# A change to a kernel

A Trainium2 kernel in raw Bass. Each change is traced through the code before it is run; then its result is given, and at the end why.

## The inputs

From the reference program:

~~~python
D_MODEL = 1024
BATCH = 1
SEQ = 512
DEPTH = 2
D_MIX = D_MODEL
D_SGU = D_MIX // 2
SGU_GROUPS = 4
SGU_GROUP_DIM = D_SGU // SGU_GROUPS
CHUNK = 128
D_ATTN = D_MIX - D_SGU
N_HEADS = 4
HEAD_DIM = D_ATTN // N_HEADS // 2
V_HEAD_DIM = 2 * HEAD_DIM
ROT_DIM = HEAD_DIM // 4
ROPE_THETA = 500000.0
Q_BLOCK = 128
D_FF = 2816
CONV_WIDTH = 3
EPS = 1e-6
D_IN = 2 * D_SGU + 3 * D_ATTN
_first_inputs = first_inputs
_narrow_inputs = first_inputs
DEPTH_2 = 1
D_RNN = D_MODEL // 2
RNN_BLOCKS = 8
RNN_BLOCK = D_RNN // RNN_BLOCKS
CONV_WIDTH_2 = 4
LRU_C = 8.0
N_HEADS_2 = 8
HEAD_DIM_2 = 64
N_KV = 2
REP = N_HEADS_2 // N_KV
D_ATT = N_HEADS_2 * HEAD_DIM_2
CMP_LEN = 32
CMP_STRIDE = 16
CMP_HIDDEN = 256
SLC_BLOCK = 64
SLC_TOPK = 16
WINDOW = 512
Q_BLOCK_2 = 64
D_FF_2 = 4 * D_MODEL
NEG = -1e30
FORCED = 1e4
_drawn_inputs = setup_inputs
def setup_inputs(seed=0):
    out = dict(first_inputs(seed))
    for name, value in second_inputs(seed + 1).items():
        if name != "x":
            out[name + "_2"] = value
    return out
def setup_inputs(seed=0):
    import zlib
    import numpy as np
    out = dict(_drawn_inputs(seed))
    spreads = {}
    factors = {'ada_b_2': 4.934,
     'conv_b_2': 7.848,
     'lru_ba_2': 64.0,
     'lru_bx_2': 24.291,
     'cmp_pos_k_2': 8.0,
     'cmp_pos_v_2': 3.628,
     'norm_rnn_out_2': 4.921,
     'norm_att_out_2': 4.714,
     'post_norm_mix_2': 3.405,
     'pre_norm_mlp_2': 3.27,
     'post_norm_mlp_2': 3.619}
    for name, (base, spread) in spreads.items():
        noise = np.random.default_rng([zlib.crc32(name.encode()), seed]).standard_normal(out[name].shape)
        drawn = base * np.exp(spread * noise) if base else spread * noise
        out[name] = __import__('jax').numpy.asarray(drawn.astype(out[name].dtype))
    for name, factor in factors.items():
        out[name] = (out[name] * factor).astype(out[name].dtype)
    return out
~~~

## The kernel

This version passes the check below. Parts that the changes do not touch are left out, as marked.

~~~python
from contextlib import ExitStack
import numpy as np
import concourse.bass as bass
from concourse import mybir
F32 = mybir.dt.float32
F32R = mybir.dt.float32r
I32 = mybir.dt.int32
ALU = mybir.AluOpType
ACT = mybir.ActivationFunctionType
AX = mybir.AxisListType
P = 128
S = 512
NT = S // P
D = 1024
DT = D // P
DEPTH = 2
HALF = D // 2
HT = HALF // P
HEADS = 4
FF = 2816
FG = FF // 256
FF2 = 4096
FG2 = FF2 // 512
EPS = 1e-6
# ... lines 25 to 32 left out
LOOK = 3
# ... lines 34 to 46 left out
FT = 2 * FF // P
# ... lines 48 to 53 left out
PI_BELOW = 3.1415925
def constants():
    ident = np.eye(P, dtype=np.float32)
# ... lines 57 to 73 left out
C_ID, C_ROT, C_CAUSAL, C_ALIBI = 0, P, 2 * P, 2 * P + S
# ... lines 75 to 80 left out
        self.kind, self.quarters, self.g0 = kind, quarters, g0
# ... lines 82 to 135 left out
class Banks:
    def __init__(self):
        self.n, self.f, self.use = [0] * 8, [0] * 8, {}
    def take(self, key, bank, quarter=None, counted=True):
        self.use[key] = (bank, self.n[bank], self.f[bank], quarter)
        self.n[bank] += 1
        if quarter is None and counted:
            self.f[bank] += 1
# ... lines 144 to 147 left out
    for hd in range(HEADS2):
# ... lines 149 to 155 left out
def bank_plan(st):
    b = Banks()
    b.ffn = {}
# ... lines 159 to 168 stand in the diff
            b.take(("vs", l, t), 3 + t, st["vs", l].g0 + 3)
        if l == 0:
            b.take("cols1", 0)
            b.take("cols2", 1)
# ... lines 173 to 193 left out
        for m in range(DT):
            b.take(("out", l, m), m % 4, st["out", l, 0].g0 + m)
        norm(("ffn", l))
        b.ffn[l] = list(b.n)
        for t in range(4):
# ... lines 199 to 206 stand in the diff
    for t in range(3):
        b.take(("kvs", t), t, st["kvs",].g0 + t)
    b.take(("vsel",), 3, st["kvs",].g0 + 3)
    b.take(("kw",), 0, st["kw",].g0)
# ... lines 211 to 229 left out
    for m in range(DT):
        b.take(("out2", m), m % 4, st["out2", 0].g0 + m)
    norm(("post_mix",))
    norm(("mlp",))
    b.ffn2 = list(b.n)
# ... lines 235 to 241 stand in the diff
    return b
def norm_plan():
    out, sq = {}, 0
    def add(e, k):
        nonlocal sq
        out[e] = (len(out), sq, k)
        sq += k
    for l in range(DEPTH):
        add(("attn", l), DT)
# ... lines 251 to 257 stand in the diff
def split_plan():
    out, k = {}, 0
    for l in range(DEPTH):
# ... lines 261 to 267 left out
def build(nc, a):
    STR = plan()
    BK = bank_plan(STR)
    NRM = norm_plan()
    SPL = split_plan()
    stripes = list(STR.values())
    by_quarter = [(st, q) for st in stripes for q in range(st.quarters)]
    with ExitStack() as ctx:
        def sb(name, shape, dt=F32, where=ctx):
            return where.enter_context(nc.sbuf_tensor(name, shape, dt))
        def sem(name):
            return ctx.enter_context(nc.semaphore(name))
# ... lines 280 to 283 left out
        n_hi = sb("n_hi", [P, DT, S], F32R)
        n_lo = sb("n_lo", [P, DT, S], F32R)
        zb = sb("zb", [P, 4096])
        zc = sb("zc", [P, 2048])
# ... lines 288 to 295 stand in the diff
        par = sb("par", [P, DEPTH, FG * 16])
        cpar = sb("cpar", [P, 17])
        small = sb("small", [P, 48])
# ... lines 299 to 310 left out
        ps = [ctx.enter_context(nc.psum_tensor(f"ps{i}", [P, S], F32)) for i in range(8)]
        full = [sem(f"full{i}") for i in range(8)]
        free = [sem(f"free{i}") for i in range(8)]
        landed = [sem(f"landed{i}") for i in range(2)]
        whi_ready, wlo_ready = sem("whi_ready"), sem("wlo_ready")
        quarter_done = sem("quarter_done")
        ada_in, ada_used = sem("ada_in"), sem("ada_used")
        consts_in, x_in, pos_in = sem("consts_in"), sem("x_in"), sem("pos_in")
        gains_in, rows_in = sem("gains_in"), sem("rows_in")
# ... lines 320 to 345 stand in the diff
                e.wait_ge(full[b], f + 1)
            else:
                e.wait_ge(quarter_done, quarter + 1)
            return ps[b]
        def emptied(e, key):
            b, n = BK[key][:2]
            e.wait_ge(free[b], n + 1)
        def freed(key):
            return free[BK[key][0]]
        def tiles(buf, k=4):
            return buf.rearrange("p (t s) -> p t s", t=k)
        ident = const[:, C_ID:C_ID + P]
# ... lines 358 to 378 left out
        def col(name, i=0, k=1):
            c = ROWS0[name][0] + i
            return cols[:, 0, c:c + k]
        nmx, lsum, rec = small[:, 0:4], small[:, 4:8], small[:, 8:12]
        vss = small[:, 12:28]
        lamd, lame, lamneg, subg = small[:, 28:32], small[:, 32:36], small[:, 36:38], small[:, 38:40]
        eps, zero1 = small[:, 40:41], small[:, 41:42]
        mxs = small[:, 44:48]
        mod = more[:, 0:ADA_T]
        gs1, gs2, pg1, pg2 = (more[:, 48 + 8 * i:56 + 8 * i] for i in range(4))
# ... lines 389 to 393 left out
        oT = xc
# ... lines 395 to 407 left out
        def ffn_h(l, f):
            return free[4 + f % 4], BK.ffn[l][4 + f % 4] + 2 * (FG - 1) + f // 4 + 1
# ... lines 410 to 413 left out
        def _(sp):
# ... lines 415 to 512 left out
            with sp.Fori(2, FG2) as j:
                sp.wait_ge(whi_ready, g0 - 4 + (j - 2) * 8)
                sp.wait_ge(wlo_ready, g0 - 4 + (j - 2) * 8)
                load_ff1(STR["ff1", 2].index % 2, j)
                sp.wait_ge(whi_ready, g0 + (j - 2) * 8)
                sp.wait_ge(wlo_ready, g0 + (j - 2) * 8)
# ... lines 519 to 525 stand in the diff
        def _(pool):
            pool.memset(ones[:, :], 1.0).then_inc(ones_set, 1)
            pool.memset(eps, EPS).then_inc(ones_set, 1)
            pool.memset(zero1, 0.0).then_inc(ones_set, 1)
            pool.memset(blkw[:, :, :, :], 0.0).then_inc(blk_zero, 1)
            pool.wait_ge(sguw_in, 16)
            pool.affine_select(out=sguw, in_=sguw, compare_op=ALU.is_ge, fill=0.0, base=0,
                               pattern=[[0, DEPTH * 4], [-1, P]], channel_multiplier=1).then_inc(sgu_masked, 1)
# ... lines 534 to 552 left out
        def _(act):
# ... lines 554 to 568 left out
            def hi(g, landed_at, used):
# ... lines 570 to 572 left out
                if used is not None:
                    act.wait_ge(quarter_done, used)
                act.activation(split_quarter(st.kind, w_hi, g % 4, q), raw_quarter(st.kind, raw[st.index % 2], q),
                               ACT.Copy).then_inc(whi_ready, 1)
            def ensure(upto):
# ... lines 578 to 598 stand in the diff
            def split_tiles(name, count, at):
                for f in range(count):
                    k = SPL[name] + f
                    split_hi(k, tb[:, k % 3, :], n_hi[:, at + f, :])
            act.wait_ge(ones_set, 3)
            def tables():
# ... lines 605 to 607 left out
                act.wait_ge(lam_dots, 1)
                act.activation(lame, lamd, ACT.Exp).then_inc(lam_exp, 1)
                act.activation(spt[:, 0:4], col("lru_lambda_2", 0, HT), ACT.Abs).then_inc(act_seq, 1)
                act.wait_ge(act_seq, 1)
                act.activation(spt[:, 4:8], spt[:, 0:4], ACT.Exp, scale=-1.0).then_inc(sp_abs, 1)
            for l in range(DEPTH):
# ... lines 614 to 623 stand in the diff
                    act.activation(u[:, t, :], filled(act, ("u", l, t))[:, :], ACT.Gelu_apprx_tanh)\
                        .then_inc(freed(("u", l, t)), 1)
                ensure(g0 + 8 + LOOK)
                if l == 0:
                    tables()
                for t in range(NT):
                    act.activation(vg[:, t, :], filled(act, ("vs", l, t))[:, :], ACT.Gelu_apprx_tanh)\
                        .then_inc(freed(("vs", l, t)), 1)
# ... lines 632 to 637 left out
                for j, name in enumerate(("q", "k")):
                    for t in range(4):
                        ensure(g0 + 8 + 4 * j + t + 1 + LOOK)
                        act.activation((qT, kT)[j][:, t, :], filled(act, (name, l, t))[:, :], ACT.Copy,
                                       scale=0.125 if j == 0 else 1.0).then_inc(freed((name, l, t)), 1)
# ... lines 643 to 647 left out
                for n in range(ATT_STEPS):
# ... lines 649 to 656 left out
                    if 0 <= n - 2 < 16:
# ... lines 658 to 660 left out
                        if uv >= 2:
                            act.wait_ge(pv_done, uv - 1)
                        act.activation(pT[v % 2][:, 0:(i + 1) * P], t_[:, 0:(i + 1) * P], ACT.Copy)\
                            .then_inc(freed(("T", l, v)), 1)
# ... lines 665 to 680 stand in the diff
                def up_steps(j, first, run_ahead):
                    act.wait_ge(par_ready, 1 + l * FG + j + 1)
                    if not first:
                        act.wait_ge(lo_ready, SPL["act", l] + 2 * j)
                    for i in range(2):
                        for t in (2 * i, 2 * i + 1):
                            run_ahead(t)
                            act.wait_ge(quarter_done, STR["up", l, 0].g0 + t + 1 if first else gq + t + 1 + 8 * (j - 1))
                            act.activation(rb[t], ps[t][:, :], ACT.Identity, bias=cpar[:, 4 * t + 3:4 * t + 4],
                                           scale=cpar[:, 4 * t + 2:4 * t + 3]).then_inc(conv_begun, 1)
# ... lines 691 to 701 left out
                with act.Fori(1, FG) as j:
                    def run_ahead(i):
                        g = gq + i + LOOK
# ... lines 705 to 717 stand in the diff
                    .then_inc(freed(("g_rnn", t)), 1)
            for t in range(4):
                ensure(g0 + 4 + t + 1 + LOOK)
                act.activation(xc[:, t, :], filled(act, ("x_rnn", t))[:, :], ACT.Identity, bias=col("conv_b_2", t),
                               scale=col("conv_w_2", 3 * HT + t)).then_inc(xr_begun, 1)
# ... lines 723 to 733 left out
            for j in range(2):
                key, vkey = ((("kvs", 2), ("vsel",)), (("kw",), ("vwin",)))[j]
# ... lines 736 to 763 left out
            split_tiles(("rnn",), HT, 0)
            for j in range(2):
                act.wait_ge(val_ready, SPL["cmp",] + j + 1)
                if j == 1:
                    act.wait_ge(quarter_done, STR["cmp", 0].g0 + 4)
                act.activation(cb_hi[:, :, :], cval[j], ACT.Copy).then_inc(hi_ready, 1)
                ensure(STR["cmp", j].g0 + 4 + LOOK)
# ... lines 771 to 777 stand in the diff
                if j == 0:
                    act.activation(kcmp, b[:, 0:62], ACT.Copy).then_inc(freed(("cout", j)), 1)
                else:
                    act.activation(vcmp[0:NCMP, :], b[0:NCMP, 0:128], ACT.Copy).then_inc(freed(("cout", j)), 1)
            def bias(hd):
                act.activation(bias_h[hd % 2], alibi, ACT.Copy, scale=SLOPES[hd])
                act.activation(bias_c[hd % 2], alibi_c, ACT.Copy, scale=SLOPES[hd]).then_inc(bias_ready, 1)
            bias(0)
            for n in range(NU + 4):
# ... lines 787 to 799 left out
                if 0 <= v < NU:
# ... lines 801 to 803 left out
                    if br == "c":
                        act.wait_ge(pv_done, 32 + before)
                        act.activation(pTc[0:NCMP, :], t_[0:NCMP, :], ACT.Copy).then_inc(freed(("T2", v)), 1)
                    else:
# ... lines 808 to 820 stand in the diff
            n0 = BK.ffn2
            gq = STR["ff1", 1].g0
            def ff1_steps(j, first, run_ahead):
                if not first:
                    act.wait_ge(lo_ready, SPL["act2",] + 4 * j)
# ... lines 826 to 838 left out
            with act.Fori(1, FG2) as j:
                def run_ahead(i):
                    g = gq + i + LOOK
# ... lines 842 to 850 stand in the diff
            chain = [0]
            def link(ins):
                chain[0] += 1
# ... lines 854 to 868 stand in the diff
                for f in range(count):
                    k = SPL[name] + f
# ... lines 871 to 883 stand in the diff
            dve.tensor_copy(cols[:, 0, 0:NROWS0], filled(dve, "cols0")[:, 0:NROWS0]).then_inc(freed("cols0"), 1)
            emptied(dve, "cols0")
            def angles():
                dve.wait_ge(lam_in, 16 * 8)
                for i in range(2):
                    ins = dve.tensor_tensor(lamp[:, 2 * i:2 * i + 2, :], lamv[:, 4 * i:4 * i + 2, :],
# ... lines 890 to 896 left out
                posf, ang, turn = zc[:, 512:1024], zc[:, 0:512], tb[:, 0, :]
                link(dve.tensor_copy(posf, zc[:, 0:512].bitcast(I32)))
                link(dve.tensor_scalar(ang, posf, const[:, C_INVF:C_INVF + 1], None, ALU.mult))
                for i in range(2):
# ... lines 901 to 907 left out
                    ins = dve.tensor_scalar(r, r, -PI_BELOW, None, ALU.max)
                ins.then_inc(ang_ready, 1)
            def parameters():
# ... lines 911 to 920 left out
                for l in range(DEPTH):
                    pv_ = par[:, l, :].rearrange("p (g j h c) -> p g j h c", g=FG, j=2, h=2)
                    for c in range(4):
                        src = cols[:, 2 + 2 * l + c // 2, FT * (c % 2):FT * (c % 2) + FT]\
# ... lines 925 to 952 left out
            for l in range(DEPTH):
# ... lines 954 to 1008 left out
                for n in range(ATT_STEPS):
# ... lines 1010 to 1017 left out
                            dve.tensor_tensor_reduce(scores[n % 2][:, m, 0:w], filled(dve, ("S", l, n, m))[:, 0:w],
                                                     causal[:, S - w:S], 1.0, LOWEST, ALU.add, ALU.max,
                                                     mxs[:, c:c + 1]).then_inc(freed(("S", l, n, m)), 1)
# ... lines 1021 to 1026 left out
                    if 0 <= v < 16:
# ... lines 1028 to 1037 left out
                        dve.scalar_tensor_tensor(probs[v % 2][:, 0:w], sc[:, 1, 0:w], rec[:, c + 1:c + 2],
                                                 probs[v % 2][:, 0:w], ALU.mult, ALU.add).then_inc(probs_ready, 1)
                    if n >= 6 and (n - 6) % 4 == 0:
                        hd = (n - 6) // 4
                        if hd < HEADS:
# ... lines 1043 to 1055 stand in the diff
                        .then_inc(freed(("out", l, m)), 1)
                for m in range(4, DT):
                    emptied(dve, ("out", l, m))
                norm_split(("ffn", l), ("ffn", l), DT, lambda f: h[:, f, :], lambda f: col("ffn_norm", l * DT + f), 0)
                n0 = BK.ffn[l]
                gq = STR["up", l, 1].g0
# ... lines 1062 to 1084 left out
                def ada_step(k):
                    dve.wait_ge(ada_in, 16 * (DT * l + 1) + 16 * k)
                    if isinstance(k, int):
                        dve.wait_ge(c_ready, 1)
                        ins = dve.tensor_scalar(ada_sum, ada_w, csilu[:, k:k + 1], None, ALU.mult)
                    else:
                        dve.wait_ge(ada_used, DT * l + k)
                        ins = dve.scalar_tensor_tensor(ada_sum, ada_w, cpar[:, 16:17], ada_sum, ALU.mult, ALU.add)
# ... lines 1093 to 1096 left out
                for first, end in ((1, DT), (DT, FG)):
                    with dve.Fori(first, end) as j:
# ... lines 1099 to 1102 left out
                        down_steps(gq + 4 + 8 * (j - 1))
                        hidden_lo(j)
                        if first == 1:
                            ada_step(j)
# ... lines 1107 to 1125 stand in the diff
                for back in (1, 2, 3):
                    ins = dve.scalar_tensor_tensor(xc[:, t, back:S], b[:, 0:S - back],
                                                   col("conv_w_2", (3 - back) * HT + t), xc[:, t, back:S],
                                                   ALU.mult, ALU.add)
                    if back < 3:
                        link(ins)
                ins.then_inc(freed(("x_rnn", t)), 1)
# ... lines 1133 to 1161 left out
            for n in range(NU + 4):
# ... lines 1163 to 1187 left out
                if 0 <= v < NU:
# ... lines 1189 to 1198 left out
                    else:
# ... lines 1200 to 1202 left out
                        dve.tensor_scalar(sc[:, 0:w], sc[:, 0:w], rec[:, v % 4:v % 4 + 1], gates[:, i, g:g + 1],
                                          ALU.mult, ALU.mult).then_inc(probs_ready, 1)
                v = n - 3
                if 0 <= v < NU and v % 18 == 17:
                    hp = v // 18
# ... lines 1208 to 1225 stand in the diff
            norm_split(("mlp",), ("mlp",), DT, lambda f: h[:, f, :], lambda f: gs2[:, f:f + 1], 0,
                       lambda f: mod[:, 24 + f:25 + f])
            dve.wait_ge(y_zero, 1)
            n0 = BK.ffn2
            gq = STR["ff1", 1].g0
# ... lines 1231 to 1250 left out
            for f in range(4, DT):
                dve.wait_ge(free[4 + f % 4], n0[4 + f % 4] + 2 * FG2)
            add_normed(("post_mlp",), pg2)
            for t in range(NT):
# ... lines 1255 to 1262 stand in the diff
                b, n = BK[key][:2]
                if n:
                    pe.wait_ge(free[b], n)
                return ps[b]
            def quarter(g):
                pe.wait_ge(whi_ready, g + 1)
                pe.wait_ge(wlo_ready, g + 1)
                return w_hi[:, g % 4, :], w_lo[:, g % 4, :]
            def product(out, l_hi, l_lo, r_hi, r_lo, start, stop):
# ... lines 1272 to 1294 stand in the diff
                    wh, wl = quarter(g0 + q)
                    for t in range(NT):
                        for k in (2 * q, 2 * q + 1):
# ... lines 1298 to 1300 left out
                    last.then_inc(quarter_done, 1)
            def tokens_narrow(key, g, width):
                wh, wl = quarter(g)
# ... lines 1304 to 1321 left out
            def turn_parameters():
                pe.wait_ge(rows_in, 16 * (4 + 4 * DEPTH))
                for i in range(1, 6):
                    key = "cols1" if i < 5 else "cols2"
# ... lines 1326 to 1331 left out
                    if i in (4, 5):
                        last.then_inc(full[b], 1)
                pe.wait_ge(sgu_masked, 1)
                for l in range(DEPTH):
                    out = bank(("wsT", l))
# ... lines 1337 to 1344 stand in the diff
                    turn_parameters()
                for j, name in enumerate(("q", "k")):
                    features([(name, l, t) for t in range(4)], STR[name, l].g0)
# ... lines 1348 to 1364 left out
                for n in range(ATT_STEPS):
# ... lines 1366 to 1380 left out
                    if 0 <= v < 16:
# ... lines 1382 to 1385 left out
                        for kt in range(i + 1):
                            last = pe.matmul(ps[6][:, i * P:(i + 1) * P], va[:, kt, hd * P:(hd + 1) * P],
                                             pT[v % 2][:, kt * P:(kt + 1) * P], start=(kt == 0), stop=(kt == i))
                        last.then_inc(pv_done, 1)
# ... lines 1390 to 1412 stand in the diff
                        pe.wait_ge(wlo_ready, g + q + 1 + turn)
                        wh, wl = w_hi[:, (g + q) % 4, :], w_lo[:, (g + q) % 4, :]
                        for m in (2 * q, 2 * q + 1):
                            pe.wait_ge(free[4 + m % 4], n0[4 + m % 4] + 2 * j + m // 4)
                            for k in range(kn):
                                c = k * 256 + (m % 2) * P
# ... lines 1419 to 1438 stand in the diff
            tokens_narrow(("vsel",), STR["kvs",].g0 + 3, P)
            features([("kw",)], STR["kw",].g0)
            tokens_narrow(("vwin",), STR["kw",].g0 + 1, P)
# ... lines 1442 to 1451 left out
            for j in range(2):
                pe.wait_ge(lo_ready, SPL["cmp",] + j + 1)
                outs = [bank(("chid", j, m)) for m in range(2)]
                g0 = STR["cmp", j].g0
                for q in range(4):
                    wh, wl = quarter(g0 + q)
# ... lines 1458 to 1479 left out
            for n in range(NU + 4):
# ... lines 1481 to 1507 left out
                if 0 <= v < NU and UNITS[v][1] != "c":
# ... lines 1509 to 1520 left out
                        last = pe.matmul(out, v2[0 if br == "s" else 1][:, kt, 64 * g:64 * g + 64],
                                         pT[PV_BEFORE[v] % 2][:, kt * P:(kt + 1) * P],
                                         start=False, stop=(br == "w" and kt == i))
# ... lines 1524 to 1531 stand in the diff
            up(STR["ff1", 0].g0, 0, SPL["mlp",])
# ... lines 1533 to 1540 stand in the diff
                    out = bank(("y", t, j))
                    for f in range(4):
                        last = pe.transpose(out[:, f * P:(f + 1) * P], h[:, 4 * j + f, t * P:(t + 1) * P], ident)
                    last.then_inc(full[BK["y", t, j][0]], 1)
# ... lines 1545 to 1563 left out
~~~

## The check

Each version is built for the chip and then run in the instruction-level simulator with its race detector on. The run must end, and the outputs must be finite and agree with the reference within bounds. A version can fail by a data race, a semaphore race, a deadlock, NaN or inf, wrong values, a read of memory that it has not written, or a refusal by the build. The simulator fills memory that was never written with NaN and refuses most reads of bytes that still belong to an earlier tile.

## Change 1, to the kernel above

~~~diff
--- before.py
+++ after.py
@@ -159,10 +159,13 @@
     for f in range(DT):
         b.take(("x", f), f)
     b.take("cols0", 0)
-    def norm(e):
-        b.take(("norm", e), 7, counted=False)
+    def norm(e, bank=7):
+        b.take(("norm", e), bank, counted=False)
+        b.take(("rstd", e), bank)
+        if e == ("final",):
+            b.take(("rstd", ("mix2",)), 2)
+    norm(("attn", 0))
     for l in range(DEPTH):
-        norm(("attn", l))
         for t in range(4):
             b.take(("u", l, t), t, st["u", l].g0 + t)
         for t in range(NT):
@@ -199,8 +202,7 @@
             b.n[t] += FG
             b.n[4 + t] += 2 * FG
         b.take(("ada", l), 0)
-    norm(("final",))
-    norm(("mix2",))
+        norm(("attn", 1) if l == 0 else ("final",), 1)
     for name in ("g_rnn", "x_rnn", "q2"):
         for t in range(4):
             b.take((name, t), t, st[name,].g0 + t)
@@ -235,7 +237,7 @@
     for t in range(4):
         b.n[t] += FG2
         b.n[4 + t] += 2 * FG2
-    norm(("post_mlp",))
+    norm(("post_mlp",), 1)
     for t in range(NT):
         for j in range(2):
             b.take(("y", t, j), 2 * (t % 2) + j)
@@ -251,7 +253,7 @@
         for h in range(HEADS):
             add(("sub", l, h), 1)
         add(("ffn", l), DT)
-    for e, k in ((("final",), DT), (("mix2",), DT), (("rnn",), HT), (("att",), HT), (("post_mix",), DT),
+    for e, k in ((("final",), 2 * DT), (("rnn",), HT), (("att",), HT), (("post_mix",), DT),
                  (("mlp",), DT), (("post_mlp",), DT)):
         add(e, k)
     return out
@@ -288,8 +290,9 @@
         zd = sb("zd", [P, 3328])
         tb = sb("tb", [P, 3, S])
         sq = sb("sq", [P, 2, S])
-        rt = sb("rt", [P, S])
-        rstd = sb("rstd", [P, S])
+        rt = sb("rt", [P, 2 * NT])
+        rstd = sb("rstd", [P, 2 * NT + 1])
+        ms = sb("ms", [P, 2 * NT])
         const = sb("const", [P, NCONST])
         ones = sb("ones", [P, P])
         cols = sb("cols", [P, 6, P])
@@ -320,26 +323,27 @@
         lam_in, sguw_in, sgub_in, cw2_in = sem("lam_in"), sem("sguw_in"), sem("sgub_in"), sem("cw2_in")
         ones_set, sgu_masked = sem("ones_set"), sem("sgu_masked")
         blk_zero, blk_in = sem("blk_zero"), sem("blk_in")
-        c_ready, mod_ready = sem("c_ready"), sem("mod_ready")
+        c_ready = sem("c_ready")
         ang_ready, rope_ready = sem("ang_ready"), sem("rope_ready")
-        lam_dots, lam_exp, lam_ready = sem("lam_dots"), sem("lam_exp"), sem("lam_ready")
+        lam_dots, lam_exp = sem("lam_dots"), sem("lam_exp")
         h_set = sem("h_set")
         sq_ready, sq_used = sem("sq_ready"), sem("sq_used")
+        means_ready = sem("means_ready")
         rstd_ready = sem("rstd_ready")
         val_ready, hi_ready, lo_ready = sem("val_ready"), sem("hi_ready"), sem("lo_ready")
         dve_seq = sem("dve_seq")
         act_seq = sem("act_seq")
         vss_ready, vroot_ready, vn_ready, qk_ready = (sem("vss_ready"), sem("vroot_ready"), sem("vn_ready"),
                                                       sem("qk_ready"))
-        max_ready, exp_ready, probs_ready, pv_done, o_ready = (sem("max_ready"), sem("exp_ready"), sem("probs_ready"),
-                                                               sem("pv_done"), sem("o_ready"))
+        max_ready, exp_ready, probs_ready, pv_done = (sem("max_ready"), sem("exp_ready"), sem("probs_ready"),
+                                                      sem("pv_done"))
         conv_begun, conv_tap, silu_done, par_ready = (sem("conv_begun"), sem("conv_tap"), sem("silu_done"),
                                                       sem("par_ready"))
         xr_begun, gate_set, decay_ready, ratio_ready, rootm_ready, rnn_ready = (
             sem("xr_begun"), sem("gate_set"), sem("decay_ready"), sem("ratio_ready"), sem("rootm_ready"),
             sem("rnn_ready"))
         sp_abs, sp_ready = sem("sp_abs"), sem("sp_ready")
-        bias_ready, y_zero, y_out, y_sent = sem("bias_ready"), sem("y_zero"), sem("y_out"), sem("y_sent")
+        bias_ready, y_zero, y_sent = sem("bias_ready"), sem("y_zero"), sem("y_sent")
         def filled(e, key):
             b, _, f, quarter = BK[key]
             if quarter is None:
@@ -519,7 +523,8 @@
                 load_ff2(STR["ff2", 1].index % 2, j - 1)
             load_ff2(room(("ff2", FG2 - 1)), FG2 - 1)
             for t in range(NT):
-                sp.wait_ge(y_out, 2 * t + 2)
+                for j in range(2):
+                    emptied(sp, ("y", t, j))
                 sp.dma_start(a["out"][0, t * P:(t + 1) * P, :], zb[:, t * D:(t + 1) * D]).then_inc(y_sent, 16)
             sp.wait_ge(y_sent, 16 * NT)
         @block.gpsimd
@@ -578,21 +583,23 @@
                 for g in range(ahead[0], min(upto, len(by_quarter))):
                     hi(g, landed_value(by_quarter[g][0]), g - 3 if g >= 4 else None)
                 ahead[0] = max(ahead[0], min(upto, len(by_quarter)))
+            def square(e, i, src, ready, scale=1.0):
+                n = NRM[e][1] + i
+                act.wait_ge(*ready)
+                if n >= 2:
+                    act.wait_ge(sq_used, n - 1)
+                act.activation(sq[:, n % 2, :], src, ACT.Square, scale=scale).then_inc(sq_ready, 1)
             def squares(e, src, ready):
-                _, sq0, k = NRM[e]
-                for f in range(k):
-                    s_, v_ = ready(f)
-                    act.wait_ge(s_, v_)
-                    if sq0 + f >= 2:
-                        act.wait_ge(sq_used, sq0 + f - 1)
-                    act.activation(sq[:, (sq0 + f) % 2, :], src(f), ACT.Square).then_inc(sq_ready, 1)
+                for f in range(NRM[e][2]):
+                    square(e, f, src(f), ready(f))
             def root(e, width):
                 num, sq0, k = NRM[e]
                 b = BK["norm", e][0]
                 act.wait_ge(sq_used, sq0 + k)
                 if num >= 1:
                     act.wait_ge(rstd_ready, num)
-                act.activation(rt[:, :], ps[b][:, :], ACT.Sqrt, bias=eps, scale=1.0 / width).then_inc(free[b], 1)
+                act.activation(rt[:, 0:NT], ps[b][:, 0:NT], ACT.Sqrt, bias=eps, scale=1.0 / width)\
+                    .then_inc(free[b], 1)
             def split_hi(k, src, dst):
                 act.wait_ge(val_ready, k + 1)
                 act.activation(dst, src, ACT.Copy).then_inc(hi_ready, 1)
@@ -614,10 +621,8 @@
                 g0 = STR["u", l].g0
                 if l == 0:
                     squares(("attn", l), lambda f: h[:, f, :], lambda f: (free[f], BK["x", f][1] + 1))
-                else:
-                    squares(("attn", l), lambda f: h[:, f, :], lambda f: ffn_h(l - 1, f))
                 root(("attn", l), D)
-                ensure(g0 + LOOK)
+                ensure(g0 + 4)
                 split_tiles(("attn", l), DT, 0)
                 for t in range(4):
                     ensure(g0 + t + 1 + LOOK)
@@ -665,16 +670,18 @@
                     if n >= 6 and (n - 6) % 4 == 0:
                         hd = (n - 6) // 4
                         if hd < HEADS:
-                            squares(("sub", l, hd), lambda f: tb[:, 2, :], lambda f: (o_ready, l * 4 + hd + 1))
+                            squares(("sub", l, hd), lambda f: tb[:, 2, :],
+                                    lambda f: (freed(("O", l, hd)), BK["O", l, hd][1] + 1))
                     if n >= 7 and (n - 7) % 4 == 0:
                         hd = (n - 7) // 4
                         root(("sub", l, hd), P)
                         k = SPL["sub", l] + hd
                         split_hi(k, tb[:, k % 2, :], n_hi[:, HT + hd, :])
-                ensure(STR["out", l, 0].g0 + DT + LOOK)
-                squares(("ffn", l), lambda f: h[:, f, :],
-                        lambda f: (freed(("out", l, f)), BK["out", l, f][1] + 1))
+                for m in range(DT):
+                    ensure(STR["out", l, 0].g0 + m + LOOK + 1)
+                    square(("ffn", l), m, h[:, m, :], (freed(("out", l, m)), BK["out", l, m][1] + 1))
                 root(("ffn", l), D)
+                ensure(STR["up", l, 0].g0 + 4)
                 split_tiles(("ffn", l), DT, 0)
                 n0 = BK.ffn[l]
                 gq = STR["up", l, 1].g0
@@ -705,13 +712,19 @@
                         hi(g, landed_value(by_quarter[g][0]) + 32 * (j - 1), g - 3 + 8 * (j - 1))
                     up_steps(j, False, run_ahead)
                 ahead[0] = gq + 8 * (FG - 1) + LOOK
-                ensure(gq + 8 * (FG - 1) + 4 + LOOK)
-            squares(("final",), lambda f: h[:, f, :], lambda f: ffn_h(DEPTH - 1, f))
-            root(("final",), D)
-            squares(("mix2",), lambda f: h[:, f, :], lambda f: (h_set, f + 1))
-            root(("mix2",), D)
+                for m in range(DT):
+                    ensure(gq + 8 * (FG - 1) + m // 2 + 1 + LOOK)
+                    if l == 0:
+                        square(("attn", 1), m, h[:, m, :], ffn_h(l, m))
+                    else:
+                        square(("final",), 2 * m, h[:, m, :], ffn_h(l, m))
+                        square(("final",), 2 * m + 1, h[:, m, :], ffn_h(l, m), col("final_norm", m))
+            act.wait_ge(means_ready, 1)
+            act.wait_ge(rstd_ready, NRM["final",][0])
+            act.activation(rt[:, :], ms[:, :], ACT.Sqrt, bias=zero1).then_inc(act_seq, 1)
+            g0 = STR["g_rnn",].g0
+            ensure(g0 + 4)
             split_tiles(("mix2",), DT, 0)
-            g0 = STR["g_rnn",].g0
             for t in range(4):
                 ensure(g0 + t + 1 + LOOK)
                 act.activation(gr[:, t, :], filled(act, ("g_rnn", t))[:, :], ACT.Gelu_apprx_tanh)\
@@ -771,7 +784,7 @@
                 for m in range(2):
                     b = filled(act, ("chid", j, m))
                     act.activation(cbias[:, m:m + 1], b[:, 62:63], ACT.Copy).then_inc(act_seq, 1)
-                    act.wait_ge(act_seq, 2 + 2 * j + m)
+                    act.wait_ge(act_seq, 3 + 2 * j + m)
                     act.activation(ghid[:, m, 0:62], b[:, 0:62], ACT.Gelu_apprx_tanh, bias=cbias[:, m:m + 1])\
                         .then_inc(freed(("chid", j, m)), 1)
                 b = filled(act, ("cout", j))
@@ -808,13 +821,14 @@
                         act.wait_ge(pv_done, 32 + before - 1)
                         act.activation(pT[before % 2][:, 0:(i + 1) * P], t_[:, 0:(i + 1) * P], ACT.Copy)\
                             .then_inc(freed(("T2", v)), 1)
-            squares(("att",), lambda f: oT[:, f, :], lambda f: (o_ready, 8 + f + 1))
+            squares(("att",), lambda f: oT[:, f, :], lambda f: (freed(("O2", f)), BK["O2", f][1] + 1))
             root(("att",), HALF)
             split_tiles(("att",), HT, HT)
-            ensure(STR["out2", 0].g0 + DT + LOOK)
-            squares(("post_mix",), lambda f: y[:, f, :],
-                    lambda f: (freed(("out2", f)), BK["out2", f][1] + 1))
+            for m in range(DT):
+                ensure(STR["out2", 0].g0 + m + LOOK + 1)
+                square(("post_mix",), m, y[:, m, :], (freed(("out2", m)), BK["out2", m][1] + 1))
             root(("post_mix",), D)
+            ensure(STR["ff1", 0].g0 + 4)
             squares(("mlp",), lambda f: h[:, f, :], lambda f: (h_set, DT + f + 1))
             root(("mlp",), D)
             split_tiles(("mlp",), DT, 0)
@@ -842,9 +856,10 @@
                     hi(g, landed_value(by_quarter[min(g, len(by_quarter) - 1)][0]) + 32 * (j - 1), g - 3 + 8 * (j - 1))
                 ff1_steps(j, False, run_ahead)
             ahead[0] = gq + 8 * (FG2 - 1) + LOOK
-            ensure(len(by_quarter))
-            squares(("post_mlp",), lambda f: y[:, f, :],
-                    lambda f: (free[4 + f % 4], BK.ffn2[4 + f % 4] + 2 * (FG2 - 1) + f // 4 + 1))
+            for m in range(DT):
+                ensure(gq + 8 * (FG2 - 1) + m // 2 + 1 + LOOK)
+                square(("post_mlp",), m, y[:, m, :],
+                       (free[4 + m % 4], BK.ffn2[4 + m % 4] + 2 * (FG2 - 1) + m // 4 + 1))
             root(("post_mlp",), D)
         @block.vector
         def _(dve):
@@ -854,15 +869,17 @@
                 ins.then_inc(dve_seq, 1)
                 dve.wait_ge(dve_seq, chain[0])
             def norm_rstd(e):
-                b, n = BK["norm", e][:2]
-                dve.wait_ge(free[b], n + 1)
-                dve.reciprocal(rstd[:, :], rt[:, :]).then_inc(rstd_ready, 1)
-                dve.wait_ge(rstd_ready, NRM[e][0] + 1)
+                emptied(dve, ("norm", e))
+                dve.reciprocal(rstd[:, 0:NT], rt[:, 0:NT]).then_inc(rstd_ready, 1)
+                return filled(dve, ("rstd", e))[:, :]
+            def rstd_read(e):
+                b = BK["rstd", e][0]
+                dve.tensor_copy(rstd[:, 2 * NT:2 * NT + 1], ps[b][:, S - 1:S]).then_inc(free[b], 1)
             def split_lo(k, src, hi_, lo_):
                 dve.wait_ge(hi_ready, k + 1)
                 dve.tensor_tensor(lo_, src, hi_, ALU.subtract).then_inc(lo_ready, 1)
             def norm_split(e, name, count, src, gain, at, shift=None):
-                norm_rstd(e)
+                factors = norm_rstd(e) if e != ("mix2",) else filled(dve, ("rstd", e))[:, :]
                 def lo_(f):
                     k = SPL[name] + f
                     split_lo(k, tb[:, k % 3, :], n_hi.bitcast(F32)[:, at + f, :], n_lo[:, at + f, :])
@@ -871,13 +888,14 @@
                     t = tb[:, k % 3, :]
                     if k >= 3:
                         dve.wait_ge(lo_ready, k - 2)
-                    ins = dve.scalar_tensor_tensor(t, src(f), gain(f), rstd[:, :], ALU.mult, ALU.mult)
+                    ins = dve.scalar_tensor_tensor(t, src(f), gain(f), factors, ALU.mult, ALU.mult)
                     if shift is not None:
                         link(ins)
                         ins = dve.tensor_scalar(t, t, shift(f), None, ALU.add)
                     ins.then_inc(val_ready, 1)
                     if f >= 1:
                         lo_(f - 1)
+                rstd_read(e)
                 lo_(count - 1)
             for f in range(DT):
                 dve.tensor_copy(h[:, f, :], filled(dve, ("x", f))[:, :]).then_inc(free[f], 1)
@@ -1043,13 +1061,13 @@
                             dve.wait_ge(pv_done, l * 16 + 4 * hd + 4)
                             dve.tensor_copy(tb[:, 2, :], ps[6][:, :]).then_inc(freed(("O", l, hd)), 1)
                             emptied(dve, ("O", l, hd))
-                            dve.tensor_copy(zero1, zero1).then_inc(o_ready, 1)
                     if n >= 7 and (n - 7) % 4 == 0:
                         hd = (n - 7) // 4
                         k = SPL["sub", l] + hd
-                        norm_rstd(("sub", l, hd))
-                        dve.scalar_tensor_tensor(tb[:, k % 2, :], tb[:, 2, :], subg[:, l:l + 1], rstd[:, :],
+                        factors = norm_rstd(("sub", l, hd))
+                        dve.scalar_tensor_tensor(tb[:, k % 2, :], tb[:, 2, :], subg[:, l:l + 1], factors,
                                                  ALU.mult, ALU.mult).then_inc(val_ready, 1)
+                        rstd_read(("sub", l, hd))
                         split_lo(k, tb[:, k % 2, :], n_hi.bitcast(F32)[:, HT + hd, :], n_lo[:, HT + hd, :])
                 for m in range(DT):
                     dve.tensor_tensor(h[:, m, :], h[:, m, :], filled(dve, ("out", l, m))[:, :], ALU.add)\
@@ -1107,19 +1125,31 @@
                 down_steps(gq + 8 * (FG - 1))
             for f in range(4, DT):
                 dve.wait_ge(*ffn_h(DEPTH - 1, f))
-            norm_rstd(("final",))
-            for f in range(DT):
-                dve.scalar_tensor_tensor(h[:, f, :], h[:, f, :], col("final_norm", f), rstd[:, :],
-                                         ALU.mult, ALU.mult).then_inc(h_set, 1)
             modulation(1)
             for dst, name, part in ((gs1, "pre_norm_mix_2", 1), (pg1, "post_norm_mix_2", 2),
                                     (gs2, "pre_norm_mlp_2", 4), (pg2, "post_norm_mlp_2", 5)):
                 last = dve.scalar_tensor_tensor(dst, mod[:, 8 * part:8 * part + 8], 1.0, col(name, 0, DT),
                                                 ALU.add, ALU.mult)
             link(last)
-            dve.wait_ge(h_set, DT)
+            link(dve.tensor_tensor(gs1, gs1, col("final_norm", 0, DT), ALU.mult))
+            sums = ps[BK["norm", ("final",)][0]]
+            dve.wait_ge(sq_used, NRM["final",][1] + 2 * DT)
+            dve.tensor_scalar(ms[:, 0:NT], sums[:, 0:NT], 1.0 / D, EPS, ALU.mult, ALU.add)
+            dve.tensor_scalar(ms[:, NT:2 * NT], sums[:, NT:2 * NT], 1.0 / D, None, ALU.mult)\
+                .then_inc(freed(("norm", ("final",))), 1)
+            emptied(dve, ("norm", ("final",)))
+            dve.scalar_tensor_tensor(ms[:, NT:2 * NT], ms[:, 0:NT], EPS, ms[:, NT:2 * NT], ALU.mult, ALU.add)\
+                .then_inc(means_ready, 1)
+            dve.wait_ge(act_seq, 2)
+            dve.reciprocal(rstd[:, 0:2 * NT], rt[:, :]).then_inc(rstd_ready, 1)
             norm_split(("mix2",), ("mix2",), DT, lambda f: h[:, f, :], lambda f: gs1[:, f:f + 1], 0,
                        lambda f: mod[:, f:f + 1])
+            factors = filled(dve, ("rstd", ("final",)))
+            for f in range(DT):
+                dve.scalar_tensor_tensor(h[:, f, :], h[:, f, :], col("final_norm", f), factors[:, :],
+                                         ALU.mult, ALU.mult).then_inc(h_set, 1)
+            emptied(dve, ("rstd", ("mix2",)))
+            rstd_read(("final",))
             for t in range(HT):
                 dve.wait_ge(xr_begun, t + 1)
                 b = filled(dve, ("x_rnn", t))
@@ -1208,18 +1238,18 @@
                     dve.wait_ge(pv_done, 32 + PV_BEFORE[v + 1])
                     dve.tensor_copy(oT[:, hp, :], ps[5 + hp % 2][:, :]).then_inc(freed(("O2", hp)), 1)
                     emptied(dve, ("O2", hp))
-                    dve.tensor_copy(zero1, zero1).then_inc(o_ready, 1)
             norm_split(("att",), ("att",), HT, lambda f: oT[:, f, :], lambda f: col("norm_att_out_2", f), HT)
             for m in range(DT):
                 dve.tensor_copy(y[:, m, :], filled(dve, ("out2", m))[:, :]).then_inc(freed(("out2", m)), 1)
             for m in range(4, DT):
                 emptied(dve, ("out2", m))
             def add_normed(e, gain):
-                norm_rstd(e)
+                factors = norm_rstd(e)
                 for f in range(DT):
-                    link(dve.scalar_tensor_tensor(y[:, f, :], y[:, f, :], gain[:, f:f + 1], rstd[:, :],
+                    link(dve.scalar_tensor_tensor(y[:, f, :], y[:, f, :], gain[:, f:f + 1], factors,
                                                   ALU.mult, ALU.mult))
                     dve.tensor_tensor(h[:, f, :], h[:, f, :], y[:, f, :], ALU.add).then_inc(h_set, 1)
+                rstd_read(e)
             add_normed(("post_mix",), pg1)
             dve.wait_ge(h_set, 2 * DT)
             dve.memset(zy[:, :], 0.0).then_inc(y_zero, 1)
@@ -1255,8 +1285,6 @@
                 for j in range(2):
                     dve.tensor_copy(zb[:, t * D + j * S:t * D + (j + 1) * S], filled(dve, ("y", t, j))[:, :])\
                         .then_inc(freed(("y", t, j)), 1)
-                    emptied(dve, ("y", t, j))
-                    dve.tensor_copy(zero1, zero1).then_inc(y_out, 1)
         @block.tensor
         def _(pe):
             def bank(key):
@@ -1272,23 +1300,51 @@
                 pe.matmul(out, l_hi, r_hi, start=start, stop=False)
                 pe.matmul(out, l_hi, r_lo, start=False, stop=False)
                 return pe.matmul(out, l_lo, r_hi, start=False, stop=stop)
+            def norm_tile(e, i):
+                n, first, end = NRM[e][1] + i, i == 0, i == NRM[e][2] - 1
+                if i == 0:
+                    bank(("norm", e))
+                b = ps[BK["norm", e][0]]
+                c0 = NT * (i % 2) if e == ("final",) else 0
+                pe.wait_ge(sq_ready, n + 1)
+                for t in range(NT):
+                    last = pe.matmul(b[:, c0 + t:c0 + t + 1], sq[:, n % 2, t * P:(t + 1) * P], ones[:, 0:1],
+                                     start=(first and t == 0), stop=(end and t == NT - 1))
+                last.then_inc(sq_used, 1)
+            def spread(e, c0=0, num=None):
+                pe.wait_ge(rstd_ready, (NRM[e][0] if num is None else num) + 1)
+                out = bank(("rstd", e))
+                for t in range(NT):
+                    last = pe.matmul(out[:, t * P:(t + 1) * P], rstd[:, c0 + t:c0 + t + 1].to_broadcast([P, P]),
+                                     ident, start=True, stop=True)
+                last.then_inc(full[BK["rstd", e][0]], 1)
             def norm_sum(e):
-                _, sq0, k = NRM[e]
-                b = bank(("norm", e))
-                for f in range(k):
-                    pe.wait_ge(sq_ready, sq0 + f + 1)
-                    pe.matmul(b[:, :], ones[:, :], sq[:, (sq0 + f) % 2, :], start=(f == 0), stop=(f == k - 1))\
-                        .then_inc(sq_used, 1)
-            def features(keys, g0, split=None):
-                for t, key in enumerate(keys):
+                for i in range(NRM[e][2]):
+                    norm_tile(e, i)
+                spread(e)
+            def features(keys, g0, split=None, beside=None):
+                first = 0
+                if split is not None:
+                    first = 2
+                    parts = [quarter(g0), quarter(g0 + 1)]
+                    outs = [bank(keys[0]), bank(keys[1])]
+                    for k in range(DT):
+                        pe.wait_ge(lo_ready, split + k + 1)
+                        for t in range(2):
+                            wh, wl = parts[t]
+                            last = product(outs[t][:, :], wh[:, k * P:(k + 1) * P], wl[:, k * P:(k + 1) * P],
+                                           n_hi[:, k, :], n_lo[:, k, :], k == 0, k == DT - 1)
+                            if k == DT - 1:
+                                last.then_inc(quarter_done, 1)
+                for t in range(first, len(keys)):
                     wh, wl = quarter(g0 + t)
-                    out = bank(key)
+                    out = bank(keys[t])
                     for k in range(DT):
-                        if split is not None and t == 0:
-                            pe.wait_ge(lo_ready, split + k + 1)
                         last = product(out[:, :], wh[:, k * P:(k + 1) * P], wl[:, k * P:(k + 1) * P],
                                        n_hi[:, k, :], n_lo[:, k, :], k == 0, k == DT - 1)
                     last.then_inc(quarter_done, 1)
+                    if beside is not None:
+                        beside(t)
             def tokens(keys, g0):
                 outs = [bank(key) for key in keys]
                 for q in range(4):
@@ -1337,8 +1393,8 @@
                     for g in range(4):
                         last = pe.transpose(out[:, g * P:(g + 1) * P], sguw[:, 4 * l + g, :], ident)
                     last.then_inc(full[BK["wsT", l][0]], 1)
+            norm_sum(("attn", 0))
             for l in range(DEPTH):
-                norm_sum(("attn", l))
                 features([("u", l, t) for t in range(4)], STR["u", l].g0, SPL["attn", l])
                 tokens([("vs", l, t) for t in range(NT)], STR["vs", l].g0)
                 if l == 0:
@@ -1390,23 +1446,35 @@
                     if n >= 7 and (n - 7) % 4 == 0:
                         norm_sum(("sub", l, (n - 7) // 4))
                 pe.wait_ge(lo_ready, SPL["sub", l] + HEADS)
-                features([("out", l, m) for m in range(DT)], STR["out", l, 0].g0)
-                norm_sum(("ffn", l))
+                features([("out", l, m) for m in range(DT)], STR["out", l, 0].g0,
+                         beside=lambda t: norm_tile(("ffn", l), t - 1) if t else None)
+                norm_tile(("ffn", l), DT - 1)
+                spread(("ffn", l))
                 n0 = BK.ffn[l]
                 def up(g, j, split=None):
                     turn = 0 if isinstance(j, int) else 8 * (j - 1)
-                    for t in range(4):
+                    def ready(t):
                         pe.wait_ge(whi_ready, g + t + 1 + turn)
                         pe.wait_ge(wlo_ready, g + t + 1 + turn)
                         pe.wait_ge(free[t], n0[t] + j)
+                    def one(t, k):
                         wh, wl = w_hi[:, (g + t) % 4, :], w_lo[:, (g + t) % 4, :]
+                        last = product(ps[t][:, :], wh[:, k * P:(k + 1) * P], wl[:, k * P:(k + 1) * P],
+                                       n_hi[:, k, :], n_lo[:, k, :], k == 0, k == DT - 1)
+                        if k == DT - 1:
+                            last.then_inc(quarter_done, 1)
+                    if split is not None:
+                        ready(0)
+                        ready(1)
                         for k in range(DT):
-                            if split is not None and t == 0:
-                                pe.wait_ge(lo_ready, split + k + 1)
-                            last = product(ps[t][:, :], wh[:, k * P:(k + 1) * P], wl[:, k * P:(k + 1) * P],
-                                           n_hi[:, k, :], n_lo[:, k, :], k == 0, k == DT - 1)
-                        last.then_inc(quarter_done, 1)
-                def down(g, j, turn, kn, split):
+                            pe.wait_ge(lo_ready, split + k + 1)
+                            one(0, k)
+                            one(1, k)
+                    for t in range(0 if split is None else 2, 4):
+                        ready(t)
+                        for k in range(DT):
+                            one(t, k)
+                def down(g, j, turn, kn, split, beside=None):
                     pe.wait_ge(lo_ready, split + kn * j + kn)
                     for q in range(4):
                         pe.wait_ge(whi_ready, g + q + 1 + turn)
@@ -1419,20 +1487,29 @@
                                 last = product(ps[4 + m % 4][:, :], wh[:, c:c + P], wl[:, c:c + P],
                                                x_hi[:, k, :], x_lo[:, k, :], k == 0, k == kn - 1)
                         last.then_inc(quarter_done, 1)
+                        if beside is not None and q:
+                            beside(q - 1)
                 gq = STR["up", l, 1].g0
                 up(STR["up", l, 0].g0, 0, SPL["ffn", l])
                 with pe.Fori(1, FG) as j:
                     up(gq, j)
                     down(gq + 4, j - 1, 8 * (j - 1), 2, SPL["act", l])
-                down(gq + 8 * (FG - 1), FG - 1, 0, 2, SPL["act", l])
+                after = ("attn", 1) if l == 0 else ("final",)
+                def sums(q):
+                    for i in range(NRM[after][2] // 4):
+                        norm_tile(after, q * NRM[after][2] // 4 + i)
+                down(gq + 8 * (FG - 1), FG - 1, 0, 2, SPL["act", l], sums)
                 pe.wait_ge(ada_used, DT * (l + 1))
                 out = bank(("ada", l))
                 for t in range(ADA_T // 2):
                     last = pe.matmul(out[:, t:t + 1], ada_sum[:, t * P:(t + 1) * P], ones[:, 0:1], start=True,
                                      stop=True)
                 last.then_inc(full[BK["ada", l][0]], 1)
-            norm_sum(("final",))
-            norm_sum(("mix2",))
+                sums(3)
+                if l == 0:
+                    spread(after)
+            spread(("mix2",), NT, NRM["final",][0])
+            spread(("final",))
             for name in ("g_rnn", "x_rnn", "q2"):
                 features([(name, t) for t in range(4)], STR[name,].g0, SPL["mix2",] if name == "g_rnn" else None)
             features([("kvs", t) for t in range(3)], STR["kvs",].g0)
@@ -1524,8 +1601,10 @@
                     last.then_inc(pv_done, 1)
             norm_sum(("att",))
             pe.wait_ge(lo_ready, SPL["att",] + HT)
-            features([("out2", m) for m in range(DT)], STR["out2", 0].g0)
-            norm_sum(("post_mix",))
+            features([("out2", m) for m in range(DT)], STR["out2", 0].g0,
+                     beside=lambda t: norm_tile(("post_mix",), t - 1) if t else None)
+            norm_tile(("post_mix",), DT - 1)
+            spread(("post_mix",))
             norm_sum(("mlp",))
             n0 = BK.ffn2
             gq = STR["ff1", 1].g0
@@ -1533,8 +1612,10 @@
             with pe.Fori(1, FG2) as j:
                 up(gq, j)
                 down(gq + 4, j - 1, 8 * (j - 1), 4, SPL["act2",])
-            down(gq + 8 * (FG2 - 1), FG2 - 1, 0, 4, SPL["act2",])
-            norm_sum(("post_mlp",))
+            after = ("post_mlp",)
+            down(gq + 8 * (FG2 - 1), FG2 - 1, 0, 4, SPL["act2",], sums)
+            sums(3)
+            spread(after)
             pe.wait_ge(h_set, 3 * DT)
             for t in range(NT):
                 for j in range(2):
~~~

### Trace

**1. Hunks in order.**
- `bank_plan`: each `norm` also takes `("rstd", e)` on its bank. `attn 1`, `final` and `post_mlp` move to bank 1, and mix2's factors take bank 2.
- `norm_plan`: `final` has 16 tiles; `mix2` leaves the plan.
- SBUF: `rt` [P,8], `rstd` [P,9], new `ms` [P,8], replacing two [P,512] tiles.
- Semaphores: `mod_ready`, `lam_ready`, `o_ready`, `y_out` go; `means_ready` comes.
- sp: output DMAs wait on `emptied(sp, ("y", t, j))`.
- act: `square` per tile, interleaved with `ensure`; `root` covers 4 columns; joint Sqrt for final/mix2; `act_seq` targets shift by one.
- dve: `norm_rstd` makes 4 columns and returns a PSUM tile; `rstd_read` frees it; the final norm is applied after mix2.
- pe: `norm_tile`, `spread`, paired first two quarters in `features`/`up`, and `beside` in `features`/`down`.

**2. Column sums.** `norm_tile` puts `sq` [128 features, 128 tokens] stationary against `ones[:, 0:1]`, giving one column per 128 tokens. Start is set only for `first and t == 0`. Do columns 1 to 3 add stale data? The Trainium skill (PSUM) says the first flag clears the written bits of the whole bank over the written quadrants, and a later unflagged write overwrites where the bit is clear. So columns 1 to 3 overwrite. For `final`, odd tiles use columns 4..7, first touched at i=1 with clear bits, and add from i=3 on. Nothing else printed writes bank 1 between; the ada product is in bank 0.

**3. Spreading.** `out[:, t*P:(t+1)*P]` = broadcast(rstd column)ᵀ @ ident, so out[m,n] = rstd[n] on every row. Four start=True products clear bits, not data, and each is complete alone. The operands are fp32 in SBUF and the output is 512 columns, one bank. The stationary operand has step 0, which the Trainium skill does not forbid or bless; it is an ordinary element step along the partition.

**4. Vector operands.** `scalar_tensor_tensor(t, src(f), gain(f), factors, ...)` has its source (`h`, `y`, `gr`, `oT` or `tb`) in SBUF and only `factors` in PSUM, so one PSUM tensor input. Legal.

**5. Handshake of one norm.** PE's last column increments `sq_used`; ACT `root` waits sq0+k, writes `rt[:,0:4]` and increments free. DVE `emptied` waits n+1, then the reciprocal increments `rstd_ready`. PE waits num+1, takes the bank at free n+1, writes, and increments full; DVE `filled` waits for it. Can the next reciprocal overwrite `rstd` under PE? No: DVE passed `filled` first, after PE's last read. `rstd_read` is behind the factor reads on the strict FIFO vector queue and writes column 8, which PE never reads. The two adjacent `rstd_read` calls, mix2 and final, are separated by `emptied(dve, ("rstd", ("mix2",)))`.

**6. sq ring.** `square` n waits `sq_used` n-1, so tile n-2 is consumed. Post-change numbering gives final tiles sq0..sq0+15, and later norms start after 16. Previously final and mix2 held 8 each, the same total.

**7. Deadlock in the out projection?** ACT for m: `ensure(g0+m+4)` handles g up to g0+m+3 and waits `quarter_done` g0+m, so outputs below m. Square m waits for DVE's add of out m and, inside this norm, tile m-2. PE does tile m-2 after out m-1, whose weights were ensured. m=0 waits on nothing of this phase; m=7 waits tile 5, issued after out 6. No cycle.

**8. Deadlock in the last down?** Let B = gq+8*(FG-1). At m=0 `ensure(B+4)` prepares all four down quarters. For `final`, square i=2 (m=1) waits tile 0, which PE reaches after q=1; q=1 needs B+1, ready, and DVE's accumulator frees. At m=6 `ensure(B+7)` waits `quarter_done` B+3; PE's q=2 comes before beside(1), which needs m=2,3, already squared. `sums(3)` follows the ada product, which needs `ada_used`, fed by DVE steps independent of these squares. `16 // 4 = 4` tiles per q cover m=2q,2q+1. No cycle.

**9. Paired quarters.** `features` takes `bank(keys[1])` before its k loop. For u of layer 1, bank 1 is released by `rstd_read`, placed before `lo_(count - 1)`; that point waits on ACT's `root` and `hi_ready` and on the spread PE has already issued. For g_rnn, bank 1 needs `rstd_read(("final",))`, after mix2's split and the final writes. Those wait on ACT and on spreads PE has already issued. ACT's `ensure(g0+4)` waits `quarter_done` g0, complete after the last down. PE stalls, but is not locked. `quarter_done` increments for t=0 before t=1 at k=7; matmuls complete in order.

**10. Norm blocking in attention.** PE at n=7+4hd now waits in `spread` for DVE's reciprocal in step n. Does DVE or ACT need PE's step n+1 first? The printed `root` and `norm_rstd` stand at the same n, and `root` already needed only PE's sum of that step. PV for `hd` was awaited at n-1. The offsets for T and PV on PE are left out; the printed lines show no forward need.

**11. Combined final/mix2.** m1 = Σh²/D + EPS, m2 = Σ(hg)²/D, from `scale=col("final_norm", m)`. `ms[4:8] = m1*EPS + m2`. Algebra: (1/√m1)/√(m2/m1+EPS) = 1/√(m2+EPS·m1). `gs1` is multiplied by `final_norm` under `link`. Correct. The second `ms` write increments free[1], and `emptied` orders the read-after-write. `h` is overwritten only after mix2 read it on DVE, and the squares were waited by `sq_used` sq0+16.

**12. Counts.** `act_seq`: 1 from tables, 2 from the Sqrt, then 3+2j+m for cmp. `rstd_ready`: one increment for final, matching the plan without mix2; `spread(("mix2",), NT, NRM["final",][0])` uses the same number. `h_set` remains 8, 16, 24, matching `DT + f + 1` and `3 * DT`. `BK.ffn` is copied after `norm(("ffn", l))`, so bank 7 includes both releases.

**13. Removed markers.** Squares for O and O2 now wait on the free increment of the very copy that wrote `tb`/`oT`. The sp wait covers both j before reading `zb` row block t. Those waits carry the same ordering as `o_ready` and `y_out`. Uses of `mod_ready` or `lam_ready` in hidden lines cannot be seen.

**14. post_mlp.** The bank 1 wait includes FG2 releases. `sums` reads `after` late, now `("post_mlp",)`, with 8//4=2 tiles. `ensure` is clipped by the quarter count. The y banks 0..3 are taken after rstd.

**15. Weighing.** No printed access lacks an order and the arithmetic holds. The riskiest new access is the multi-column accumulation with a single start in a reused bank; `start=(first and t == 0)` with `bank(("norm", e))` closes it. Remaining risk lies in hidden loop offsets around the now blocking `norm_sum` and in the broadcast stationary operand. The forecast is a pass.

Verdict before the run: it passes the check (chance of passing: 80 in 100).

### Result

The version passed the check.

## Why change 1 passed

A near version failed with a data race:

~~~text
RaceCondition: Single-core race (core 0)
WRITE(rstd) without proper synchronization with prior op WRITE(rstd) which is DVE instruction #1115, but this WRITE is only synchronized with DVE instructions through #1113.
Prior Instruction I-4597 : DVE TensorCopy out=[dt.float32@rstd_set+8:[[9, 128], [1, 1]]] in=[dt.float32@ps2_set+511:[[512, 128], [1, 1]]]  update:S[free2]++1
Current Instruction I-4609 : DVE TensorCopy out=[dt.float32@rstd_set+8:[[9, 128], [1, 1]]] in=[dt.float32@ps1_set+511:[[512, 128], [1, 1]]]  update:S[free1]++1
~~~

From that version to this one:

~~~diff
--- before.py
+++ after.py
@@ -1149,4 +1149,5 @@
                 dve.scalar_tensor_tensor(h[:, f, :], h[:, f, :], col("final_norm", f), factors[:, :],
                                          ALU.mult, ALU.mult).then_inc(h_set, 1)
+            emptied(dve, ("rstd", ("mix2",)))
             rstd_read(("final",))
             for t in range(HT):
~~~

The easiest place to break was the pair of `rstd_read` calls around the final norm. Each writes the same scratch column, `rstd[:, 2 * NT:2 * NT + 1]`. `norm_split(("mix2",), ...)` writes it from bank 2. `rstd_read(("final",))` writes it again from bank 1, with no new norm between them.

Without the wait, the checker stops there. The prior write reads `ps2_set+511` and updates `free2`; the current one reads `ps1_set+511`; both write `rstd_set+8`. The message says DVE was synchronized only through #1113 while the prior write is #1115. That likely reflects the `hi_ready` wait in `lo_(count - 1)`, which proves only the last `val_ready` instruction, issued two before the copy. The wait for the final factors rests on older work.

The one differing line, `emptied(dve, ("rstd", ("mix2",)))`, waits on the `free2` increment carried by the earlier copy, so the second write is ordered.

The rule comes from the message: two DVE writes to the same bytes need a wait or an explicit drain that covers the first, and issue order does not count. The column sums hold by the PSUM page's rule: one start clears the bank's bits, so later columns overwrite first and then add.

The trace in hindsight. Step 5 decided the race question. It named column 8, the two `rstd_read` calls and the `emptied` line between them, but never said that this write-write pair was the danger; step 15 placed the main risk in the column sums instead.

Step 7 is false in "m=0 waits on nothing of this phase": `square(("ffn", l), 0, ...)` waits for the add of output 0, as the same step says of every m. The cycle check still holds, since output 0 needs no square.

Steps 10 and 13 leaned on left-out lines. The pass settles, for the simulator, their doubts about PE offsets and hidden uses of removed semaphores, and the step 3 doubt about the broadcast stationary operand. Its behaviour on the chip was not run.

To carry over. When a change releases PSUM banks by copies into one shared scratch column, check each pair of successive copies for a wait or an explicit drain that covers the first one, above all where the two banks differ and nothing of a new norm stands between them.
